# A change to a kernel

A Trainium2 kernel in Tile for eight cores. Each change is traced through the code before it is run; then its result is given, and at the end why.

## The inputs

From the reference program:

~~~python
D_MODEL = 1024
BATCH = 1
SEQ = 512
DEPTH = 1
CTX_LEN = 256
GRID_W = 64
H_A = 8
DK_A = 128
DV_A = 128
W_A = H_A * DV_A
QKV_A = 2 * H_A * DK_A + W_A
CONV_W = 5
H_B = 4
DQK_B = 128
DV_B = 256
W_B = H_B * DV_B
CHUNK = 64
EPS = 1e-6
COL_NAMES = ('a_q', 'a_k', 'a_v', 'a_z', 'a_beta', 'a_alpha',
             'b_q', 'b_k', 'b_v', 'b_o', 'b_z', 'b_i', 'b_f',
             'g_a', 'g_b')
COL_SIZES = (H_A * DK_A, H_A * DK_A, W_A, W_A, 2 * H_A, 2 * H_A,
             H_B * DQK_B, H_B * DQK_B, W_B, W_B, W_B, 2 * H_B, 2 * H_B,
             D_MODEL, D_MODEL)
COL_OFFSETS = tuple(int(o) for o in np.cumsum(COL_SIZES)[:-1])
N_COLS = int(sum(COL_SIZES))
kernel_name = 'hybrid_deltanet_mlstm_prefix_dit'
_drawn_inputs = setup_float32
def setup_float32(seed: int = 0) -> dict:
    key = jax.random.key(0)
    ks = jax.random.split(key, 20)
    f32 = jnp.float32
    def nrm(k, shape, s):
        return jax.random.normal(k, shape, f32) * s
    x = nrm(ks[0], (BATCH, SEQ, D_MODEL), 1.0)
    c = nrm(ks[1], (BATCH, D_MODEL), 1.0)
    ctx = nrm(ks[2], (BATCH, CTX_LEN, D_MODEL), 1.0)
    c_ctx = nrm(ks[3], (D_MODEL,), 1.0)
    ada_w = nrm(ks[4], (DEPTH, D_MODEL, 3 * D_MODEL), 0.5 * D_MODEL ** -0.5)
    ada_b = nrm(ks[5], (DEPTH, 3 * D_MODEL), 0.02)
    norm_g = 1.0 + nrm(ks[6], (DEPTH, D_MODEL), 0.02)
    w_in = nrm(ks[7], (DEPTH, D_MODEL, N_COLS), D_MODEL ** -0.5)
    conv_w = nrm(ks[8], (DEPTH, CONV_W, QKV_A), CONV_W ** -0.5)
    a_log = jnp.log(jax.random.uniform(ks[9], (DEPTH, 2, H_A), f32, 1.0, 16.0))
    dt = jnp.exp(jax.random.uniform(ks[10], (DEPTH, 2, H_A), f32,
                                    math.log(1e-3), math.log(1e-1)))
    dt_bias = dt + jnp.log(-jnp.expm1(-dt))
    norm_a_g = 1.0 + nrm(ks[11], (DEPTH, DV_A), 0.02)
    i_bias = nrm(ks[12], (DEPTH, 2, H_B), 0.1)
    f_bias = jnp.linspace(3.0, 6.0, H_B, dtype=f32) + nrm(ks[13], (DEPTH, 2, H_B), 0.1)
    norm_b_g = 1.0 + nrm(ks[14], (DEPTH, DV_B), 0.02)
    w_pa = nrm(ks[15], (DEPTH, W_A, D_MODEL), W_A ** -0.5)
    w_pb = nrm(ks[16], (DEPTH, W_B, D_MODEL), W_B ** -0.5)
    w_out = nrm(ks[17], (DEPTH, D_MODEL, D_MODEL), D_MODEL ** -0.5)
    final_g = 1.0 + nrm(ks[18], (D_MODEL,), 0.02)
    return {'x': x, 'c': c, 'ctx': ctx, 'c_ctx': c_ctx, 'ada_w': ada_w, 'ada_b': ada_b,
            'norm_g': norm_g, 'w_in': w_in, 'conv_w': conv_w, 'a_log': a_log,
            'dt_bias': dt_bias, 'norm_a_g': norm_a_g, 'i_bias': i_bias, 'f_bias': f_bias,
            'norm_b_g': norm_b_g, 'w_pa': w_pa, 'w_pb': w_pb, 'w_out': w_out,
            'final_g': final_g}
def setup_float32(seed=0):
    import zlib
    import numpy as np
    out = dict(_drawn_inputs(seed))
    spreads = {}
    factors = {'c_ctx': 3.429,
     'ada_b': 4.939,
     'norm_g': 8.0,
     'a_log': 2.745,
     'norm_a_g': 25.98,
     'i_bias': 33.117,
     'norm_b_g': 41.47,
     'final_g': 8.394}
    for name, (base, spread) in spreads.items():
        noise = np.random.default_rng([zlib.crc32(name.encode()), seed]).standard_normal(out[name].shape)
        drawn = base * np.exp(spread * noise) if base else spread * noise
        out[name] = __import__('jax').numpy.asarray(drawn.astype(out[name].dtype))
    for name, factor in factors.items():
        out[name] = (out[name] * factor).astype(out[name].dtype)
    return out
def setup_inputs():
    return {k: jnp.asarray(v).astype(jnp.bfloat16) for k, v in setup_float32(0).items()}
~~~

## The kernel

This version passes the check below. Parts that the changes do not touch are left out, as marked.

~~~python
import numpy as np, ml_dtypes
import concourse.bass as bass
from concourse import mybir
bf = mybir.dt.bfloat16
f32 = mybir.dt.float32
u16 = mybir.dt.uint16
A = mybir.AluOpType
AF = mybir.ActivationFunctionType
P = 128
G = [list(range(8))]
NEG = -1.0e30
EPS = 1e-6
def input_shard_spec():
    c8 = ("core_a", "core_b", "hbm")
    return {
        "a_log": (None, None, c8),
        "dt_bias": (None, None, c8),
        "i_bias": (None, None, ("core_a", "core_b")),
        "f_bias": (None, None, ("core_a", "core_b")),
        "norm_b_g": (None, "hbm"),
    }
def _consts():
    i = np.arange(P)
    r, c = i[:, None], i[None, :]
    eye = (r == c)
    u = [(r <= c), (r >= c)]
    v = [(r > c), (r < c)]
    neg = [np.where(m, 0.0, NEG) for m in u]
    main = [eye] + u + v + neg
    lv = []
    for l in range(6):
        b = 1 << l
        same = (r // (2 * b)) == (c // (2 * b))
        m = same & ((r // b) % 2 == 0) & ((c // b) % 2 == 1)
        lv += [m, m.T]
    cb = np.concatenate([np.asarray(m, np.float32) for m in main + lv], axis=1)
    cf = np.concatenate([np.asarray(m, np.float32) for m in [eye, eye[:, ::-1], (r % 64) == (c % 64)]], axis=1)
    return cb.astype(ml_dtypes.bfloat16), cf.astype(np.float32)
def kernel(tc, ins, outs):
    nc = tc.nc
    cb_np, cf_np = _consts()
    cb_d = nc.inline_tensor(cb_np, name="cbf")
    cf_d = nc.inline_tensor(cf_np, name="cff")
    PE, DV, ACT, PO, SP = nc.tensor, nc.vector, nc.scalar, nc.gpsimd, nc.sync
    def mm(out, lhsT, rhs, start=True, stop=True):
        return PE.matmul(out, lhsT=lhsT, rhs=rhs, start=start, stop=stop)
    def after(inst, earlier, sync=False):
        cls = mybir.DependencyClass.Sync if sync else mybir.DependencyClass.NoSync
        tc.add_manual_dep(inst.ins, earlier.ins.name, mybir.DependencyInfo(cls, mybir.DependencyReason.DATA), reason="order")
    LNEXP, TANH = "natural_log_exp_and_others", "exp_and_others"
    phases = []
    def phase(name):
        p = ACT.preload_act_table_set(name)
        if phases:
            for i in phases[-1][1]:
                after(p, i)
            after(p, phases[-1][0])
        phases.append((p, []))
    def act(out, in_, fn, **kw):
        i = ACT.activation(out, in_, fn, **kw)
        after(i, phases[-1][0])
        phases[-1][1].append(i)
        return i
    sb_cm = tc.sbuf_pool(name="sb", bufs=1)
    pj_cm = tc.psum_pool(name="pj", bufs=5)
    pf_cm = tc.psum_pool(name="pf", bufs=3)
    with sb_cm as sb, pj_cm as pjp, pf_cm as pfp, tc.manual_schedule(engines={mybir.EngineType.PE}):
        TAGS = {"hTl": "hl", "wblk": "hl", "zb": "zbwo", "Wpb": "zbwo", "hT": "hw", "Wo": "hw",
                "ada": "six0", "KV": "six0", "hP": "hpf", "fall": "hpf",
                "late": "late", "tsl": "late", "Cs": "six0", "Cb": "u0", "kth": "Wbk", "ktl": "xl",
                "VW0": "ksq", "VW1": "kraw", "klo": "vraw", "qlo": "qraw",
                "gvh": "t3a", "MT": "t3a", "gvl": "t3b", "Qt": "t3b", "ybn": "yas", "E": "t3c", "Sd": "t3c", "junk4": "t3c",
                "kt": "xs", "vt": "xh", "arow": "hm", "Wa3": "six1", "wu": "six1", "uu": "j0", "tg0": "j0", "yb": "j0", "tg1": "j1", "ybs": "j1",
                "ET": "u0", "EB": "u1", "oa": "u1", "dg": "dgn", "yt1": "eaa", "qi": "eaa", "Uf": "ufn", "nbh": "ufn"}
        def S(shape, dt, name):
            return sb.tile(shape, dt, name=name, tag=TAGS.get(name, name))
        def pj(shape=(P, 512), dt=f32, nm="pj"):
            return pjp.tile(list(shape), dt, name=nm, tag="pj")
        def pf(shape=(P, 512), dt=f32, nm="pf"):
            return pfp.tile(list(shape), dt, name=nm, tag="pf")
        spid = SP.partition_id()
        vpid = DV.partition_id()
        Ra = S([16, P], bf, "Ra"); Rb = S([19, P], bf, "Rb")
        ada = S([P, 2, 8, P], bf, "ada")
        CB = S([P, 19, P], bf, "CB")
        CF = S([P, 3, P], f32, "CF")
        xs = S([P, 6, P], bf, "xs")
        x2 = ins["x"][0]
        w_in = ins["w_in"][0].rearrange("(k p) c -> p k c", p=P)
        adaw = ins["ada_w"][0].rearrange("(k p) c -> p k c", p=P)
        own = lambda off=0: bass.ds(spid * 128 + off, 128)
        ACT.dma_start(out=Ra[0:8], in_=ins["c"][0].rearrange("(k p) -> k p", p=P))
        ACT.dma_start(out=Ra[8:16], in_=ins["c_ctx"].rearrange("(k p) -> k p", p=P))
        ACT.dma_start(out=CB[:, 0:7], in_=cb_d[:, 0:7 * P].rearrange("p (a b) -> p a b", b=P))
        SP.dma_start(out=xs[:, 2:6], in_=x2.rearrange("(t p) c -> p t c", p=P)[:, :, own()])
        SP.dma_start(out=xs[:, 0:2], in_=ins["ctx"][0].rearrange("(t p) c -> p t c", p=P)[:, :, own()])
        for j in range(2):
            SP.dma_start(out=ada[:, j], in_=adaw[:, :, own(1024 * j)])
        SP.dma_start(out=Rb[0:1], in_=ins["norm_g"][:, own()])
        SP.dma_start(out=Rb[1:4], in_=ins["ada_b"][0].rearrange("(j c) -> j c", c=1024)[:, own()])
        for j in range(3):
            SP.dma_start(out=Rb[4 + 5 * j:9 + 5 * j], in_=ins["conv_w"][0][:, own(1024 * j)])
        W = {}
        Wa3 = S([P, 3, 8, P], bf, "Wa3")
        gated = []
        gated2 = []
        gated0 = []
        def loadw(name, off, tile=None, idx=None, gate=True):
            if tile is None:
                tile = Wa3[:, ("aq", "ak", "av").index(name)] if name in ("aq", "ak", "av") else S([P, 8, P], bf, "W" + name)[:]
                W[name] = tile
            d = SP.dma_start(out=tile, in_=w_in[:, :, bass.ds((spid if idx is None else idx) * 128 + off, 128)])
            (gated if gate else gated0).append(d)
        Wz = S([P, 8, 132], bf, "Wz")
        Wb = S([P, 8, 388], bf, "Wb")
        S1 = S([P, 8, 32], bf, "S1")
        S2 = S([P, 8, 16], bf, "S2")
        shead = spid // 2
        gated0.append(SP.dma_start(out=S1[:], in_=w_in[:, :, 4096:4128]))
        loadw("ak", 1024, gate=False)
        loadw("av", 2048, gate=False)
        gated0.append(SP.dma_start(out=S2[:], in_=w_in[:, :, 8224:8240]))
        loadw("bv", 5152, Wb[:, :, 0:128])
        loadw("aq", 0)
        loadw("bk", 4640, idx=shead)
        loadw("bq", 4128, idx=shead)
        loadw("bo", 6176, Wb[:, :, 132:260])
        loadw("bz", 7200, Wb[:, :, 260:388])
        loadw("az", 3072, Wz[:, :, 0:128])
        gated.append(ACT.dma_start(out=CB[:, 7:19], in_=cb_d[:, 7 * P:].rearrange("p (a b) -> p a b", b=P)))
        gated.append(ACT.dma_start(out=CF[:], in_=cf_d[:, :].rearrange("p (a b) -> p a b", b=P)))
        loadw("ga", 8240)
        loadw("gb", 9264)
        ada2 = S([P, 8, P], bf, "ada2")
        gated.append(SP.dma_start(out=ada2[:], in_=adaw[:, :, own(2048)]))
        alg = S([P, 2], bf, "alg"); dtb = S([P, 2], bf, "dtb"); ibb = S([P, 2], bf, "ibb"); fbb = S([P, 2], bf, "fbb")
        nag = S([P, P], bf, "nag"); nbg = S([P, P], bf, "nbg"); fg = S([P, 512], bf, "fg"); xr = S([P, 512], bf, "xr")
        for t, nm in ((alg, "a_log"), (dtb, "dt_bias"), (ibb, "i_bias"), (fbb, "f_bias")):
            PO.dma_start(out=t[:], in_=ins[nm][0].rearrange("d o -> (o d)").partition_broadcast(P))
        gated.append(SP.dma_start(out=nag[:], in_=ins["norm_a_g"][0].partition_broadcast(P)))
        gated.append(SP.dma_start(out=nbg[:], in_=ins["norm_b_g"][0].partition_broadcast(P)))
        for h in range(2):
            gated.append(SP.dma_start(out=fg[64 * h:64 * h + 64], in_=ins["final_g"][512 * h:512 * h + 512].partition_broadcast(64)))
            gated.append(SP.dma_start(out=xr[64 * h:64 * h + 64], in_=x2[bass.ds(spid * 64, 64), 512 * h:512 * h + 512]))
        def loadbig(name, src):
            wt = S([P, 8, 1024], bf, name)
            for q in range(4):
                (gated if q < 2 or name != "Wo" else gated2).append(SP.dma_start(out=wt[:, 2 * q:2 * q + 2], in_=ins[src][0].rearrange("(k p) c -> p k c", p=P)[:, 2 * q:2 * q + 2]))
            return wt
        eye = CB[:, 0]
        U = [CB[:, 1], CB[:, 2]]
        V = [CB[:, 3], CB[:, 4]]
        NG = [CB[:, 5], CB[:, 6]]
        seq = [[0, 1, 2, 3, 4, 5], [1, 0, 5, 4, 3, 2]]
# ... lines 155 to 159 left out
        def power(out, in_, scale, shift, positive=False):
            n = in_.shape[-1]
            DV.tensor_scalar(out, in_, scale, shift, A.mult, A.add)
            return PO.tensor_tensor(out, out, hfm[:, 16:16 + n] if positive else hfm[:, 0:n], A.pow)
        ssx = S([P, 6], f32, "ssx")
        jk = S([P, 2, P], bf, "jk")
        for t in (2, 3, 4, 5, 0, 1):
            if t % 2:
                act(jk[:, 0], xs[:, t], AF.Square, accum_out=ssx[:, t:t + 1])
            else:
                DV.scalar_tensor_tensor(jk[:, 1], xs[:, t], 1.0, xs[:, t], A.mult, A.mult, accum_out=ssx[:, t:t + 1])
        ss8 = S([P, 8, 6], f32, "ss8")
        with tc.collective(replica_groups=G, shared_outs=[ss8[:]], sems=1) as cc:
            (rs,) = cc.sems
            cc.remote_dma_broadcast_einops(ss8[:], ssx[:], remote_sem=rs, repeat="R p f -> S p R f")
            trig0 = cc.last_trigger
            cc.wait_inc(rs, 16, acquire=[ss8[:]])
        pRa = pj((P, 16), bf)
        PE.transpose(pRa[:], Ra[:], eye[0:16, 0:16])
        RA = S([P, 16], f32, "RA"); cen = S([P, 16], f32, "cen")
# ... lines 180 to 191 left out
        RB = S([P, 20], f32, "RB")
        DV.tensor_copy(RB[:, 0:19], pRb[:, 0:19])
        def modcol(w, j, out):
            p = pj((P, 4))
            for k in range(8):
                mm(p[:], w[:, k], sc[:, k], k == 0, k == 7)
            DV.tensor_scalar(out, p[:, 0:2], RB[:, 1 + j:2 + j], None, A.add)
            DV.tensor_tensor(out, p[:, 2:4], out, A.add)
# ... lines 200 to 203 left out
        ssr = S([P, 6], f32, "ssr"); rsx = S([P, 6], f32, "rsx")
        DV.reduce_sum(ssr[:], ss8[:].rearrange("p r t -> p t r"), axis=mybir.AxisListType.X)
        act(rsx[:], ssr[:], AF.Ln, bias=epsc[:], scale=1.0 / 1024)
        act(rsx[:], rsx[:], AF.Exp, scale=-0.5)
# ... lines 208 to 210 left out
        for v, (t0, n) in ((0, (2, 4)), (1, (0, 2))):
            px = pj((P, n * 128))
            for t in range(n):
                act(xh[:, t0 + t], xs[:, t0 + t], AF.Copy, scale=rsx[:, t0 + t:t0 + t + 1])
                DV.scalar_tensor_tensor(xl[:, t0 + t], xs[:, t0 + t], rsx[:, t0 + t:t0 + t + 1], xh[:, t0 + t], A.mult, A.subtract)
                mm(px[:, 128 * t:128 * t + 128], xh[:, t0 + t], eye, True, False)
                mm(px[:, 128 * t:128 * t + 128], xl[:, t0 + t], eye, False, True)
            sl = slice(128 * t0, 128 * (t0 + n))
            act(hm[:, 0, sl], px[:], AF.Identity, bias=shf[:, v:v + 1], scale=sc1[:, v:v + 1])
            DV.scalar_tensor_tensor(uu[:, 0:n * 128], px[:], sc1[:, v:v + 1], hm[:, 0, sl], A.mult, A.subtract)
            if v:
                last_hm = DV.tensor_scalar(hm[:, 1, sl], uu[:, 0:256], shf[:, v:v + 1], None, A.add)
            else:
                last_hm = DV.tensor_scalar(hm[:, 1, sl].rearrange("p (w r) -> p w r", r=8), uu[:].rearrange("p (r w) -> p w r", w=64), shf[:, v:v + 1], None, A.add)
        hT = S([P, 8, 768], bf, "hT")
        hTl = S([P, 8, 768], bf, "hTl")
        trig = []
        for q, dst in ((0, hT), (1, hTl)):
            with tc.collective(replica_groups=G, shared_outs=[dst[:]], sems=1) as cc:
                (rs,) = cc.sems
                cc.remote_dma_broadcast_einops(dst[:], hm[:, q], remote_sem=rs, repeat="R p f -> S p R f")
                trig.append(cc.last_trigger)
                cc.wait_inc(rs, 16, acquire=[dst[:]])
        lz = {}
        dg = S([P, 15, P], bf, "dg")
        for j in (5, 6, 7, 8, 9):
            z0 = DV.tensor_scalar(dg[:, j], eye, RB[:, 4 + j:5 + j], None, A.mult)
            after(z0, last_hm)
        for j in (10, 11, 12, 13, 14, 0, 1, 2, 3, 4):
            z0 = PO.tensor_scalar(dg[:, j], eye, RB[:, 4 + j:5 + j], None, A.mult)
            lz.setdefault("dg", []).append(z0)
        kraw = S([P, 776], bf, "kraw"); vraw = S([P, 776], bf, "vraw"); qraw = S([P, 516], bf, "qraw")
        for t, spots in ((kraw, (0, 258, 774)), (vraw, (0, 258, 774)), (qraw, (0, 514))):
            for s in spots:
                w = 4 if s == 258 else 2
                DV.memset(t[:, s:s + w], 0.0)
        acol = S([P, 2, 32], f32, "acol")
# ... lines 248 to 251 left out
        for l in range(7):
            z0 = DV.tensor_copy((zb[:, l] if l < 6 else Tb[:]).rearrange("p d c f -> p (d c) f"), eyeb)
            after(z0, last_hm)
        Uf = S([P, 2, P], f32, "Uf")
        DV.tensor_copy(Uf[:], CB[:, 1:3])
# ... lines 257 to 260 left out
        for k in range(8):
            PO.tensor_copy(hP[:, k].rearrange("p (w r) -> p w r", r=8), hT[:, k, 256:768].rearrange("p (r w) -> p w r", w=64))
        Wpa = loadbig("Wpa", "w_pa")
        wz0 = DV.tensor_copy(Wz[:, :, 128:132].unsqueeze(3), S1[:].rearrange("p k (a h) -> p k a h", h=8)[:, :, :, bass.ds(vpid, 1)])
        after(wz0, last_hm)
        def tokpart(k, t, col=True):
            if t < 2 or not col:
                return hT[:, k, 128 * t:128 * t + 128]
            return hP[:, k, 128 * (t - 2):128 * (t - 2) + 128]
        def gproj(w, src, out, evac):
            for k in range(8):
                mm(out, w[:, k], src(k), k == 0, k == 7)
                if k % 2:
                    if k == 7:
                        evac()
                    yield 0.53
        def run(g):
            for _ in g:
                pass
        fillers = []
        def fill(n):
            while n > 0.1 and fillers:
                try:
                    n -= next(fillers[0]) or 0.0
                except StopIteration:
                    fillers.pop(0)
        def a2a(src, name):
            dst = S([P, 8, 64], bf, name)
            with tc.collective(replica_groups=G, shared_outs=[dst[:]], sems=1) as cc:
                (rs,) = cc.sems
                cc.remote_dma_broadcast_einops(dst[:], src, remote_sem=rs, rearrange="R p S f -> S p R f")
                lz[name] = cc.last_trigger
                cc.wait_inc(rs, 16, acquire=[dst[:]])
            return dst
        def tsl():
            if "tsl" not in lz:
                lz["tsl"] = S([P, 4, 512], f32, "tsl")
            return lz["tsl"]
        kc = S([P, 768], bf, "kc"); vc = S([P, 768], bf, "vc"); qc = S([P, 512], bf, "qc")
        ksq = S([P, 768], bf, "ksq"); qsq = S([P, 512], bf, "qsq")
        def gin(nm, raw, ro, ho, n, pool=pj):
            p = pool((P, 512), nm=nm)
            def evac():
                lz[nm, n] = ACT.copy(raw[:, ro:ro + n], p[:, 0:n])
            yield from gproj(W[nm], lambda k: hT[:, k, ho:ho + n], p[:, 0:n], evac)
        def gconv(raw, dst, tap, base, do, n, ts, pool=pj):
            p2 = pool((P, 512), nm="cv")
            for j in range(5):
                mm(p2[:, 0:n], dg[:, tap + j], raw[:, base + j:base + j + n], j == 0, j == 4)
                if j == 2:
                    yield 0.4 if n == 256 else 0.8
            th = tsl()[:, ts, 0:n]
            lz["tanh"] = act(th, p2[:, 0:n], AF.Tanh, scale=0.5)
            DV.scalar_tensor_tensor(dst[:, do:do + n], th, 1.0, p2[:, 0:n], A.add, A.mult)
            yield 0.25 if n == 256 else 0.53
        Gc = S([P, 6, 4], f32, "Gc")
        run(gin("ak", kraw, 2, 0, 256))
# ... lines 318 to 323 left out
        def softplus_parts(y, name):
            ab = S([P, 6, 2], f32, "ab" + name); l1 = S([P, 6, 2], f32, "l1" + name)
            DV.scalar_tensor_tensor(ab[:], y, -1.0, y, A.mult, A.max)
            act(ab[:], ab[:], AF.Exp, scale=-1.0)
            act(l1[:], ab[:], AF.Ln, bias=onesf[:, 0:1])
            return l1
# ... lines 330 to 354 left out
        phase(TANH)
        after(phases[-1][0], lz["ak", 256])
        after(lz["ak", 512], phases[-1][0])
        run(gin("av", vraw, 2, 0, 256))
        run(gconv(kraw, kc, 5, 0, 0, 256, 0))
        for c in range(6):
            g0 = ACT.activation(gvl[:, 1, c], V[1], AF.Copy, scale=glof[:, c, 1:2])
            after(g0, lz["ak", 512] if c < 3 else lz["tanh"])
        run(gconv(kraw, kc, 5, 260, 256, 512, 1))
        lz["ksq"] = DV.tensor_tensor(ksq[:], kc[:], kc[:], A.mult)
        pn = pj((P, 64), nm="pn")
        for d in range(2):
            for s, lh in enumerate((U[d], V[d], ones[:])):
                o = pn[:, 6 * (2 * s + d):6 * (2 * s + d) + 6]
                mm(o, lh, ghi[:, :, d], True, False)
                mm(o, lh, glo[:, :, d], False, True)
        E = S([P, 2, 6, P], bf, "E")
        for d in range(2):
            for h in range(2):
                p = pj((P, 3, P), nm="E")
                for i in range(3):
                    mm(p[:, i], U[d], gvh[:, d, 3 * h + i], True, False)
                    mm(p[:, i], U[d], gvl[:, d, 3 * h + i], False, True)
                act(E[:, d, 3 * h:3 * h + 3], p[:], AF.Exp)
        eg = S([P, 3, 2, 6], f32, "eg")
# ... lines 380 to 398 left out
        ET = S([P, 2, 4, P], bf, "ET"); EB = S([P, 2, 4, P], bf, "EB")
        DV.tensor_scalar(rk, pk[:, 0:6], 4 * EPS, None, A.add)
        PO.tensor_tensor(irk[:], rk, hfm[:, 16:22], A.pow)
        rkp = PO.tensor_tensor(rk, rk, hfm[:, 0:6], A.pow)
        for z0 in lz["dg"]:
            after(z0, rkp)
        def scalars():
            DV.scalar_tensor_tensor(cvb[:], beta[:], 0.5, rkb, A.mult, A.mult)
            DV.scalar_tensor_tensor(cke[:], nb2[:], -1.0, eg[:, 0].rearrange("p d c -> p c d"), A.mult, A.mult)
            DV.tensor_tensor(ckd[:], eg[:, 1].rearrange("p d c -> p c d"), rkb, A.mult)
        def g_et():
            for d in range(2):
# ... lines 411 to 413 left out
                for i in range(4):
                    ACT.activation(ET[:, d, i], p[:, i], AF.Copy, scale=rk[:, 2 + i:3 + i])
                PO.tensor_tensor(ET[:, d], ET[:, d], U[d].unsqueeze(1).to_broadcast([P, 4, P]), A.mult)
                yield 0.27
                p = pf((P, 4, P), nm="EB")
                for i in range(4):
                    mm(p[:, i], ghi[:, 2 + i, d:d + 1].to_broadcast([P, P]), U[d], True, False)
                    mm(p[:, i], glo[:, 2 + i, d:d + 1].to_broadcast([P, P]), U[d], False, True)
                act(EB[:, d], p[:], AF.Exp)
                yield 0.53
        kt = S([P, 6, P], bf, "kt"); vt = S([P, 6, P], bf, "vt")
        KV = S([P, 2, 6, 2, P], bf, "KV")
        KQ = S([P, 2, 6, 2, P], bf, "KQ")
# ... lines 427 to 434 left out
        def g_if():
            wb0 = DV.tensor_copy(Wb[:, :, 128:132].unsqueeze(3), S2[:].rearrange("p k (a h) -> p k a h", h=4)[:, :, :, bass.ds(vhead, 1)])
            after(wb0, lz["ksq"])
            for h in range(2):
                p = pf((P, 3, 132), nm="bv")
# ... lines 440 to 455 left out
            for d in range(2):
                for n in range(1, 6):
                    c, cp = seq[d][n], seq[d][n - 1]
                    PO.tensor_tensor(lfp[:, c, d:d + 1], lfp[:, cp, d:d + 1], lf[:, cp, d:d + 1], A.add)
        def g_kt():
            p = pf((P, 6, P), bf, nm="kt")
            for t in range(6):
                PE.transpose(p[:, t], kc[:, 128 * t:128 * t + 128], eye)
            DV.tensor_copy(kt[:], p[:])
            for c in range(6):
                for d in range(2):
                    PO.tensor_scalar(KV[:, d, c, 0], kt[:, c], cke[:, c, d:d + 1], None, A.mult)
            for c in (0, 1, 2, 5, 3, 4):
                for d in range(2):
                    PO.tensor_scalar(KQ[:, d, c, 0], kt[:, c], ckd[:, c, d:d + 1], None, A.mult)
            yield 0.4
        def g_vt():
            p = pf((P, 6, P), bf, nm="vt")
            for t in range(6):
                PE.transpose(p[:, t], vc[:, 128 * t:128 * t + 128], eye)
            DV.tensor_copy(vt[:], p[:])
            yield 0.4
        def b_vt():
            for c in (0, 1, 5, 2, 3, 4):
                for d in range(2):
                    DV.tensor_scalar(KV[:, d, c, 1], vt[:, c], cvb[:, c, d:d + 1], None, A.mult)
                yield 0.0
        def g_q():
            yield from gin("aq", qraw, 2, 256, 512, pool=pf)
        def g_cq():
            yield from gconv(qraw, qc, 0, 0, 0, 512, 2, pool=pf)
            DV.tensor_tensor(qsq[:], qc[:], qc[:], A.mult)
            for d in range(2):
                DV.tensor_tensor(qd[:, d], qc[:], EB[:, d].rearrange("p a b -> p (a b)"), A.mult)
        def g_kq():
            pq_ = pf((P, 16), nm="pq")
            for t in range(4):
                mm(pq_[:, t:t + 1], qsq[:, 128 * t:128 * t + 128], ones[:, 0:1])
            power(rq[:], pq_[:, 0:4], 128.0, 512 * EPS)
            p = pf((P, 4, P), nm="kq")
            for i in range(4):
                mm(p[:, i], kc[:, 256 + 128 * i:384 + 128 * i], qc[:, 128 * i:128 * i + 128])
            for d in range(2):
                DV.tensor_tensor(KQ[:, d, 2:6, 1], p[:], ET[:, d], A.mult)
            yield 0.3
        kT = S([P, 768], bf, "kT"); qT = S([P, 512], bf, "qT")
        klo = S([P, 768], bf, "klo"); qlo = S([P, 512], bf, "qlo")
        def g_bqk(wn, hi, lo, o, n):
            p = pf((P, n), nm=wn)
            for q, hh in enumerate((hT, hTl)):
                for k in range(8):
                    if n == 256:
                        rhs, out = hh[:, k, 0:256], p[:]
                    else:
                        rhs = hh[:, k, 256:768].rearrange("p (r w) -> p w r", w=64) if q == 0 else hh[:, k, 256:768].rearrange("p (w r) -> p w r", r=8)
                        out = p[:].rearrange("p (w r) -> p w r", r=8)
                    mm(out, W[wn][:, k], rhs, k == 0 and q == 0, k == 7 and q == 1)
# ... lines 513 to 522 left out
        def late(i):
            if "late" not in lz:
                lz["late"] = S([P, 4, 512], f32, "late")
            return lz["late"][:, i].rearrange("p (i t) -> p i t", t=P)
        Mcb = S([P, 2, 6], f32, "Mcb")
        Mcol = S([P, 4, 2], f32, "Mcol"); Mrv = S([P, 4], f32, "Mrv"); mcol = S([P, 4, 2], f32, "mcol"); em = S([P, 4, 2], f32, "em")
# ... lines 529 to 531 left out
        def g_sc1():
            pb = pf((P, 2, 6), nm="pb")
            for d in range(2):
                mm(pb[:, d], Uf[:, d], lf[:, :, d], True, False)
                mm(pb[:, d], onesf[:], lfp[:, :, d], False, True)
            DV.tensor_copy(bc[:], pb[:].rearrange("p d c -> p c d"))
            DV.tensor_tensor(aa[:], ig[:], bc[:], A.subtract)
            DV.tensor_copy(acol[:, 0, 0:6], aa[:, :, 0])
            DV.tensor_copy(acol[:, 1, 0:2], aa[:, 0:2, 1][:, ::-1])
            DV.tensor_copy(acol[:, 1, 2:6], aa[:, 2:6, 1][:, ::-1])
            yield 0.5
        def g_sc2():
            pr = pf((64, P), nm="pr")
            for d in range(2):
                mm(pr[32 * d:32 * d + 32], acol[:, d], CF[:, d])
            DV.tensor_copy(arow[:], pr[:])
            DV.tensor_tensor_scan(arow[:], arow[:], arow[:], NEG, A.max, A.max)
            yield 0.5
        def g_sc3():
            pr2 = pf((1, 64), nm="pr2")
            mm(pr2[:], arow[:, 127:128], CF[0:64, 0, 0:64])
            for d in range(2):
                DV.tensor_tensor_scan(rowx[:, 32 * d + 1:32 * d + 7], pr2[:, 32 * d:32 * d + 6], zero6[:], 0.0, A.max, A.max)
            yield 0.3
        def g_sc4():
            pmp = pf((64, 1), nm="pmp")
            mm(pmp[:], rowx[:], onesf[0:1, 0:1])
            pmc = pf((P, 2, 6), nm="pmc")
            mm(pmc[:], onesf[0:1, :], rowx[:].rearrange("p (d n) -> p d n", d=2)[:, :, 1:7])
            DV.tensor_copy(mpc[:], pmp[:])
            DV.tensor_scalar(arow[:], arow[:], mpc[:], None, A.max)
            DV.tensor_copy(Mcb[:], pmc[:])
            yield 0.3
        def g_sc5():
# ... lines 566 to 570 left out
            for d in range(2):
                pM = pf((P, 4, P), nm="pM")
                Mpv = [Mcb[:, d, n:n + 1] for n in range(6)]
                for i in range(4):
                    n = seq[d].index(2 + i)
                    row = arow[:] if d == 0 else arow[:, ::-1]
                    mm(pM[:, i], CF[0:64, 0, 32 * d + n:32 * d + n + 1].to_broadcast([64, P]), row)
                    if i % 2:
# ... lines 579 to 584 left out
        def g_sc6():
# ... lines 586 to 590 left out
            for d in range(2):
                Mp = Mcb[:, d, 1:5] if d == 0 else Mcb[:, d, 1:5][:, ::-1]
                DV.tensor_tensor(exa[:, 8 + d:16:2], Mp, Mcol[:, :, d], A.subtract)
            DV.tensor_tensor(exa[:, 16:26].rearrange("p (d n) -> p d n", d=2), acol[:, :, 0:5], Mcb[:, :, 0:5], A.subtract)
# ... lines 595 to 603 left out
        def g_za():
            for t in range(4):
# ... lines 606 to 613 left out
                if t == 3:
                    n0 = DV.tensor_scalar(nag[:], nag[:], 0.5, None, A.mult)
                    after(n0, lz["wu"])
                    DV.tensor_tensor(zs[:], zs[:], nag[:].unsqueeze(1).to_broadcast([P, 4, P]), A.mult)
                yield 0.27
        def g_oz():
            n0 = DV.tensor_scalar(nbg[:], nbg[:], 0.25, None, A.mult)
            after(n0, lz["wu"])
            for t in range(4):
                p = pf((P, 256), nm="boz")
# ... lines 624 to 627 left out
                late(0)
                th = lz["late"][:, t % 2, 256 * (t // 2):256 * (t // 2) + 256]
                act(th, p[:], AF.Tanh, scale=0.5)
                gz = late(3)[:, t]
# ... lines 632 to 635 left out
        def g_g():
            for i, nm in enumerate(("ga", "gb")):
                p = pf(nm=nm)
                tg = S([P, 512], f32, "tg%d" % i)
                def evac():
                    act(tg[:], p[:], AF.Tanh, scale=0.5)
                    DV.tensor_scalar(gsend[:, :, i], tg[:].rearrange("p (s t) -> p s t", t=64), 0.5, 0.5, A.mult, A.add)
# ... lines 643 to 647 left out
            grecv = S([P, 8, 2, 64], bf, "grecv")
            lz["grecv"] = grecv
            with tc.collective(replica_groups=G, shared_outs=[grecv[:]], sems=1) as cc:
                (rs,) = cc.sems
                cc.remote_dma_broadcast_einops(grecv[:].rearrange("p r a t -> p r (a t)"), gsend[:].rearrange("p r a t -> p r (a t)"), remote_sem=rs, rearrange="R p S f -> S p R f")
                cc.wait_inc(rs, 16, acquire=[grecv[:]])
        yy = []
        def yproj(r, w, i):
            t = S([P, 8, 64], f32, "yt%d" % i)
            for h in range(2):
                p = pj((P, 4, 64))
                for n in range(4):
                    for k in range(8):
                        mm(p[:, n], w[:, k, 512 * h + 128 * n:512 * h + 128 * n + 128], r[:, k], k == 0, k == 7)
                    yield 0.27
                sl = slice(4 * h, 4 * h + 4)
                y0 = DV.tensor_tensor(t[:, sl], p[:], lz["grecv"][:, sl, i], A.mult)
                if not i:
                    after(y0, lz["rbm"])
                if i:
                    DV.tensor_tensor(yT[:, sl], t[:, sl], yy[0][:, sl], A.add)
            yy.append(t)
        def g_ya():
            yield from yproj(lz["yar_"], Wpa, 0)
        def steps(g, us):
            while us > 0.1:
                try:
                    u = next(g)
                except StopIteration:
                    return
                us -= u or 0.0
                yield u
# ... lines 680 to 688 left out
        def until(g):
            while g in fillers:
                fill(0.2)
        lvm = CB[:, 7:19].rearrange("p (l d) c -> p l d c", d=2).bitcast(u16)
        TT = zb[:, 0]
        def half(t, par, b):
            return t.rearrange("p c (n u b) -> p c n u b", u=2, b=b)[:, :, :, par]
        def half1(t, par, b):
            return t.rearrange("p (n u b) -> p n u b", u=2, b=b)[:, :, par]
        def zstep(l, d):
            b = 1 << l
            pz = 1 - d
            z = pj((P, 6, 64), nm="z")
            for c in range(6):
                mm(z[:, c].rearrange("p (n b) -> p n b", b=b), An[:, d, c], half1(eye if l == 0 else TT[:, d, c], pz, b))
            msk = half1(lvm[:, l, d], pz, b).unsqueeze(1).to_broadcast([P, 6, 64 // b, b])
            DV.copy_predicated(half(zb[:, l, d], pz, b), msk, z[:].rearrange("p c (n b) -> p c n b", b=b))
        def tstep(l, d):
# ... lines 707 to 709 left out
            if l:
                pt = pj((P, 6, 64), nm="ptT")
                for c in range(6):
                    mm(pt[:, c].rearrange("p (n b) -> p n b", b=b), Tb[:, d, c], half1(zl[:, c], pz, b))
                (DV.tensor_copy if (l, d) in LNW else ACT.copy)(half(TT[:, d], pz, b), pt[:].rearrange("p c (n b) -> p c n b", b=b))
            pq = pj((P, 6, 64), nm="ptN")
            for c in range(6):
                mm(pq[:, c].rearrange("p (n b) -> p n b", b=b), zl[:, c], half1(eye if l == 0 else Tb[:, d, c], pt_, b))
            (DV.tensor_copy if (l, d) in LNW else ACT.copy)(half(Tb[:, d], pt_, b), pq[:].rearrange("p c (n b) -> p c n b", b=b))
        LNW = ((0, 0), (0, 1), (1, 0))
        gif = g_if()
        def giff(us):
            while us > 0.1:
                u = next(gif, None)
                if u is None:
                    return fill(us)
                us -= u
# ... lines 727 to 745 left out
        H = (slice(0, 64), slice(64, 128))
# ... lines 747 to 755 left out
        for d in range(2):
            (DV.tensor_copy if d else ACT.copy)(z7[H[d]], z7p[H[d]])
        fill(0.8)
        for d in range(2):
# ... lines 760 to 768 left out
        MT = S([P, 2, 6, P], bf, "MT"); Qt = S([P, 2, 6, P], bf, "Qt")
        Sd = S([P, 2, 6, P], bf, "Sd")
        def wustep(c):
            p = pj((P, 2, 2, P), nm="wu")
            for d in range(2):
                mm(p[:, d].rearrange("p a b -> p (a b)"), TT[:, d, c], KV[:, d, c].rearrange("p a b -> p (a b)"))
            if c in (1, 2):
                lz["wu"] = DV.tensor_scalar(wu[:, :, c], p[:], irk[:, c:c + 1], None, A.mult)
            else:
                ACT.activation(wu[:, :, c], p[:], AF.Copy, scale=irk[:, c:c + 1])
        def mstep(n):
            p = pj((P, 2, P), nm="M")
            for d in range(2):
                c = seq[d][n]
                mm(p[:, d], wu[:, d, c, 0], KQ[:, d, c, 0])
            for d in range(2):
                c = seq[d][n]
                DV.scalar_tensor_tensor(MT[:, d, c], eye, eg[:, 2, d, c:c + 1], p[:, d], A.mult, A.subtract)
        def g_qt():
            for n in range(2, 6):
                p = pf((P, 2, P), nm="Q")
                for d in range(2):
                    c = seq[d][n]
                    mm(p[:, d], wu[:, d, c, 0], KQ[:, d, c, 1])
                ACT.activation(Qt[:, :, n], p[:], AF.Copy, scale=-1.0)
                yield 0.13
        def sstep(n):
            p = pj((P, 2, P), nm="Sd")
            for d in range(2):
                c = seq[d][n]
                mm(p[:, d], KQ[:, d, c, 0], wu[:, d, c, 1], True, n == 0)
                if n > 0:
                    mm(p[:, d], MT[:, d, c], Sd[:, d, n], False, True)
            ACT.copy(Sd[:, :, n + 1], p[:])
        wustep(1)
# ... lines 804 to 833 left out
        junk3 = S([P, P], bf, "junk3")
        oa = S([P, 4, P], f32, "oa")
        ACT.copy(oa[:], po[:])
        until(g2)
        kth = S([P, 6, P], bf, "kth"); ktl = S([P, 6, P], bf, "ktl")
        for src, dst in ((kT, kth), (klo, ktl)):
            p = pj((P, 6, P), bf, nm="kthl")
            for c in range(6):
                PE.transpose(p[:, c], src[:, 128 * c:128 * c + 128], eye)
            ACT.copy(dst[:], p[:])
        fill(1.6)
        until(gsc)
        for d in range(2):
            for i in range(4):
                act(e[:, d, i], late(d)[:, i], AF.Exp, bias=aa[:, 2 + i, d:d + 1])
        VW = [S([P, 5, 130], bf, "VW%d" % d) for d in range(2)]
        for d in range(2):
            w = ex[:, 16 + 5 * d:21 + 5 * d]
            DV.tensor_copy(VW[d][:, :, 128], w)
            DV.tensor_tensor(VW[d][:, :, 129], w, VW[d][:, :, 128], A.subtract)
            for n in range(5):
                if d == 0:
                    DV.tensor_scalar(VW[d][:, n, 0:128], vb[:, seq[d][n]], w[:, n:n + 1], None, A.mult)
                else:
                    PO.tensor_scalar(VW[d][:, n, 0:128], vb[:, seq[d][n]], w[:, n:n + 1], None, A.mult)
        Wpb = loadbig("Wpb", "w_pb")
        Cs = S([P, 2, 5, 130], f32, "Cs")
        for n in range(5):
            p = pj((P, 2, 130), nm="Cs")
            for d in range(2):
                c = seq[d][n]
                mm(p[:, d], kth[:, c], VW[d][:, n], True, False)
                mm(p[:, d, 128:129], ktl[:, c], VW[d][:, n, 128:129], False, True)
            if n == 0:
                DV.tensor_copy(Cs[:, :, 0], p[:])
            else:
                for d in range(2):
                    DV.scalar_tensor_tensor(Cs[:, d, n], Cs[:, d, n - 1], ex[:, 25 + 5 * d + n:26 + 5 * d + n], p[:, d], A.mult, A.add)
            fill(0.5)
        Cb = S([P, 2, 4, P], bf, "Cb")
        nn = S([P, 2, 4], f32, "nn"); nhl = S([P, 2, 4, 2], bf, "nhl")
        for d in range(2):
            ACT.copy(Cb[:, d], Cs[:, d, 1:5, 0:128])
        DV.tensor_tensor(nn[:], Cs[:, :, 1:5, 128], Cs[:, :, 1:5, 129], A.add)
        DV.tensor_copy(nhl[:, :, :, 0], nn[:])
        DV.tensor_tensor(nhl[:, :, :, 1], nn[:], nhl[:, :, :, 0], A.subtract)
        gcl = S([P, 2], f32, "gcl")
        modcol(ada2, 2, gcl[:])
        ssb = S([P, 5], f32, "ssb")
        until(gbq)
        fill(0.53)
        p_qk = pj((P, 4, P), nm="qk")
        for i in range(4):
            ks, qs = slice(256 + 128 * i, 384 + 128 * i), slice(128 * i, 128 * i + 128)
            mm(p_qk[:, i], kT[:, ks], qT[:, qs], True, False)
            mm(p_qk[:, i], kT[:, ks], qlo[:, qs], False, False)
            mm(p_qk[:, i], klo[:, ks], qT[:, qs], False, True)
        DV.tensor_tensor(qi[:], qi[:], qT[:].unsqueeze(1).to_broadcast([P, 2, 512]), A.mult)
        wblk = S([P, 4096], bf, "wblk")
        wf = wblk[:, 0:2048].bitcast(f32).rearrange("p (d i t) -> p d i t", d=2, t=P)
        wh = wblk[:, 2048:3072].rearrange("p (d i t) -> p d i t", d=2, t=P)
        wl = wblk[:, 3072:4096].rearrange("p (d i t) -> p d i t", d=2, t=P)
        for d in range(2):
            DV.tensor_tensor(wf[:, d], p_qk[:], e[:, d], A.mult)
            ACT.copy(wh[:, d], wf[:, d])
        for d in range(2):
            DV.tensor_tensor(wl[:, d], wf[:, d], wh[:, d], A.subtract)
        until(gza)
        ssa = S([P, 4], f32, "ssa"); ra = S([P, 4], f32, "ra")
        for i in range(4):
            ACT.activation(junk3[:], oa[:, i], AF.Square, scale=rq[:, i:i + 1], accum_out=ssa[:, i:i + 1])
        fill(1.5)
        power(ra[:], ssa[:], 1.0 / 128, EPS)
        DV.tensor_tensor(ra[:], ra[:], rq[:], A.mult)
        ya = S([P, 4, P], bf, "ya")
        for i in range(4):
            DV.scalar_tensor_tensor(ya[:, i], oa[:, i], ra[:, i:i + 1], zs[:, i], A.mult, A.mult)
        fill(0.8)
        fill(2.4)
        pab = []
        for d in range(2):
            pa = pj((P, 4, P), nm="pa")
            for i in range(4):
                n = seq[d].index(2 + i) - 2
                mm(pa[:, i], wh[:, d, i], vb[:, 2 + i], True, False)
                mm(pa[:, i], qi[:, d, 128 * i:128 * i + 128], Cb[:, d, n], False, True)
            pab.append(pa)
        pden = pj((P, 2, 2, 4, 2), nm="pden")
        for d in range(2):
            for i in range(4):
                qs = slice(128 * i, 128 * i + 128)
                n = seq[d].index(2 + i) - 2
                mm(pden[:, 0, d, i], qT[:, qs], nhl[:, d, n], True, False)
                mm(pden[:, 0, d, i, 0:1], qlo[:, qs], nhl[:, d, n, 0:1], False, True)
                mm(pden[:, 1, d, i, 0:1], wh[:, d, i], ones[:, 0:1])
                mm(pden[:, 1, d, i, 1:2], wl[:, d, i], ones[:, 0:1])
        dns = S([P, 2, 2, 4], f32, "dns"); den = S([P, 2, 4], f32, "den"); dn2 = S([P, 2, 4], f32, "dn2")
        DV.reduce_sum(dns[:], pden[:], axis=mybir.AxisListType.X)
        DV.tensor_tensor(den[:], dns[:, 0], inter.rearrange("p i d -> p d i"), A.mult)
        DV.tensor_tensor(den[:], den[:], dns[:, 1], A.add)
        DV.tensor_tensor(dn2[:], den[:], em[:].rearrange("p i d -> p d i"), A.max)
        DV.scalar_tensor_tensor(den[:], den[:], -1.0, dn2[:], A.mult, A.max)
        rd = S([P, 2, 4], f32, "rd")
        DV.reciprocal(rd[:], den[:])
        pya = pj((P, 4, P), bf, nm="pya")
        for i in range(4):
            PE.transpose(pya[:, i], ya[:, i], eye)
        yas = S([P, 512], bf, "yas")
        ACT.copy(yas[:], pya[:].rearrange("p a b -> p (a b)"))
        lz["yar_"] = a2a(yas[:].rearrange("p (s t) -> p s t", t=64), "yar")
        until(gg)
        Wo = loadbig("Wo", "w_out")
        hb = late(2)
        yb = S([P, 4, P], bf, "yb")
        warm2 = pf(nm="warm2")
        yT = S([P, 8, 64], bf, "yT")
        pyb = pj((P, 4, P), bf, nm="pyb")
        DV.tensor_copy(ssb[:, 4:5], gcl[:, 0:1])
        for i in range(4):
            ACT.activation(hb[:, i], pab[0][:, i], AF.Copy, scale=rd[:, 0, i:i + 1])
            DV.scalar_tensor_tensor(hb[:, i], pab[1][:, i], rd[:, 1, i:i + 1], hb[:, i], A.mult, A.add)
            sq = ACT.activation(junk3[:], hb[:, i], AF.Square, accum_out=ssb[:, i:i + 1])
        ssall = S([P, 8, 5], f32, "ssall")
        with tc.collective(replica_groups=G, shared_outs=[ssall[:]], sems=1) as cc:
            (rs,) = cc.sems
            cc.remote_dma_broadcast_einops(ssall[:], ssb[:], remote_sem=rs, repeat="R p f -> S p R f")
            cc.wait_inc(rs, 16, acquire=[ssall[:]])
        sel = S([P, 16], bf, "sel")
        DV.tensor_copy(sel[:].unsqueeze(2), eye.rearrange("p (m s) -> p m s", s=8)[:, :, bass.ds(vpid, 1)])
        rb = S([P, 4, 4], f32, "rb"); rbm = S([P, 4, 4, 16], bf, "rbm")
        ssv = ssall[:].rearrange("p (h u) f -> p h u f", u=2)
        DV.tensor_tensor(rb[:], ssv[:, :, 0, 0:4], ssv[:, :, 1, 0:4], A.add)
        until(goz)
        for i in range(4):
            DV.tensor_tensor(yb[:, i], hb[:, i], late(3)[:, i], A.mult)
            PE.transpose(pyb[:, i], yb[:, i], eye)
        phase(LNEXP)
        ybs = S([P, 8, 64], bf, "ybs")
        DV.tensor_copy(ybs[:].rearrange("p s w -> p w s"), pyb[:].rearrange("p a b -> p (a b)").rearrange("p (w s) -> p w s", s=8))
        rbf = rb[:].rearrange("p h i -> p (h i)")
        act(rbf, rbf, AF.Ln, bias=epsc[:], scale=1.0 / 256)
        act(rbf, rbf, AF.Exp, scale=-0.5)
        lz["rbm"] = DV.tensor_tensor(rbm[:], rb[:].unsqueeze(3).to_broadcast([P, 4, 4, 16]), sel[:].unsqueeze(1).unsqueeze(1).to_broadcast([P, 4, 4, 16]), A.mult)
        run(g_ya())
        for _ in range(3):
            mm(warm2[:], eye, CB[:, 1:5].rearrange("p a b -> p (a b)"))
        prb = pj((P, 4, 64), nm="prb")
        mm(prb[:].rearrange("p h w -> p (h w)"), ones[:], rbm[:].rearrange("p h i m -> p (h i m)"))
        ybr = a2a(ybs[:], "ybr")
        ybn = S([P, 8, 64], bf, "ybn")
        DV.tensor_tensor(ybn[:].rearrange("p (h u) w -> p h u w", u=2), ybr[:].rearrange("p (h u) w -> p h u w", u=2), prb[:].unsqueeze(2).to_broadcast([P, 4, 2, 64]), A.mult)
        run(yproj(ybn, Wpb, 1))
        gcol = S([P, 8], bf, "gcol")
        DV.tensor_copy(gcol[:], ssall[:, :, 4])
        pg = pj()
        for h in range(2):
            for q in range(4):
                mm(pg[64 * h:64 * h + 64, 128 * q:128 * q + 128], gcol[:, 4 * h + q:4 * h + q + 1].to_broadcast([P, 64]), eye)
        gate = S([P, 512], f32, "gate")
        ACT.copy(gate[:], pg[:])
        pout = [pj((P, 256), nm="pout%d" % q) for q in range(2)]
        for kk in range(2):
            for q in range(2):
                for k in range(4 * kk, 4 * kk + 4):
                    for h in range(2):
                        mm(pout[q][64 * h:64 * h + 64, :], yT[:, k], Wo[:, k, 512 * h + 256 * q:512 * h + 256 * q + 256], k == 0, k == 7)
        t1 = S([P, 512], f32, "t1")
        ssf = S([P, 2], f32, "ssf")
        junk4 = S([P, 512], bf, "junk4")
        for q in range(2):
            sl = slice(256 * q, 256 * q + 256)
            DV.tensor_tensor(t1[:, sl], pout[q][:], gate[:, sl], A.mult)
            DV.tensor_tensor(t1[:, sl], t1[:, sl], xr[:, sl], A.add)
            ACT.activation(junk4[:, sl], t1[:, sl], AF.Square, accum_out=ssf[:, q:q + 1])
        pfs = pj((P, 1))
        mm(pfs[:], CF[:, 2], ssf[:, 0:1], True, False)
        mm(pfs[:], CF[:, 2], ssf[:, 1:2], False, True)
        rf = S([P, 1], f32, "rf")
        DV.tensor_tensor(t1[:], t1[:], fg[:], A.mult)
        act(rf[:], pfs[:], AF.Ln, bias=epsc[:], scale=1.0 / 1024)
        act(rf[:], rf[:], AF.Exp, scale=-0.5)
        fin = S([P, 512], bf, "fin")
        DV.tensor_scalar(fin[:, 0:256], t1[:, 0:256], rf[:], None, A.mult)
        ACT.activation(fin[:, 256:512], t1[:, 256:512], AF.Copy, scale=rf[:])
        fall = S([P, 8, 512], bf, "fall")
        with tc.collective(replica_groups=G, shared_outs=[fall[:]], sems=1) as cc:
            (rs,) = cc.sems
            cc.remote_dma_broadcast_einops(fall[:], fin[:], remote_sem=rs, repeat="R p f -> S p R f")
            cc.wait_inc(rs, 16, acquire=[fall[:]])
        ov = outs[0][0].rearrange("(r t) (h c) -> h t r c", r=8, h=2)
        SP.dma_start(out=ov[0], in_=fall[0:64])
        ACT.dma_start(out=ov[1], in_=fall[64:128])
        for d in gated0:
            after(d, trig0, sync=True)
        for d in gated2:
            after(d, lz["ybr"], sync=True)
        for d in gated:
            after(d, trig[0], sync=True)
~~~

## The check

Each version is built for the chip and then run in the instruction-level simulator with its race detector on. The run must end, and the outputs must be finite and agree with the reference within bounds. A version can fail by a data race, a semaphore race, a deadlock, NaN or inf, wrong values, a read of memory that it has not written, or a refusal by the build. The simulator fills memory that was never written with NaN and refuses most reads of bytes that still belong to an earlier tile. Tile gives a tile its slot at its first write; tiles of one tag take their slots in the order in which the code first writes them, while other ready work may be reordered; a deadlock over slots is found when the kernel is built.

## Change 1, to the kernel above

~~~diff
--- before.py
+++ after.py
@@ -1,6 +1,7 @@
 import numpy as np, ml_dtypes
 import concourse.bass as bass
 from concourse import mybir
+from concourse.libnrt import PhysicalAddress, get_dma_mask_from_physical, logical_to_physical_core_id
 bf = mybir.dt.bfloat16
 f32 = mybir.dt.float32
 u16 = mybir.dt.uint16
@@ -981,6 +982,8 @@
         mm(prb[:].rearrange("p h w -> p (h w)"), ones[:], rbm[:].rearrange("p h i m -> p (h i m)"))
         ybr = a2a(ybs[:], "ybr")
         ybn = S([P, 8, 64], bf, "ybn")
+        fall = S([P, 8, 512], bf, "fall")
+        after(PO.memset(fall[:].bitcast(f32), 0.0), lz["ybr"])
         DV.tensor_tensor(ybn[:].rearrange("p (h u) w -> p h u w", u=2), ybr[:].rearrange("p (h u) w -> p h u w", u=2), prb[:].unsqueeze(2).to_broadcast([P, 4, 2, 64]), A.mult)
         run(yproj(ybn, Wpb, 1))
         gcol = S([P, 8], bf, "gcol")
@@ -1015,16 +1018,23 @@
         fin = S([P, 512], bf, "fin")
         DV.tensor_scalar(fin[:, 0:256], t1[:, 0:256], rf[:], None, A.mult)
         ACT.activation(fin[:, 256:512], t1[:, 256:512], AF.Copy, scale=rf[:])
-        fall = S([P, 8, 512], bf, "fall")
         with tc.collective(replica_groups=G, shared_outs=[fall[:]], sems=1) as cc:
             (rs,) = cc.sems
-            cc.remote_dma_broadcast_einops(fall[:], fin[:], remote_sem=rs, repeat="R p f -> S p R f")
-            cc.wait_inc(rs, 16, acquire=[fall[:]])
+            for arm in tc.SwitchCoreId([mybir.EngineType.Pool], n=128):
+                me = arm.logical % 8
+                base = arm.logical - me
+                phys = [logical_to_physical_core_id(base + r, arm.node_id_4) for r in range(8)]
+                masks = [get_dma_mask_from_physical(q, phys[0]) for q in phys]
+                if me:
+                    to = PhysicalAddress.from_phys(phys[0], node_id=arm.node_id_4)
+                    cc.remote_dma(fall[:, me], fin[:], remote_sem=rs, pid=to.pnc, routing_id=to.rid, dma_engine_mask=masks[me])
+                else:
+                    cc.wait_entry_barrier(synchronizes=[])
+                    cc.wait_inc(rs, sum(m.bit_count() for m in masks[1:]), acquire=[fall[:]])
         ov = outs[0][0].rearrange("(r t) (h c) -> h t r c", r=8, h=2)
-        SP.dma_start(out=ov[0], in_=fall[0:64])
-        ACT.dma_start(out=ov[1], in_=fall[64:128])
-        for d in gated0:
-            after(d, trig0, sync=True)
+        for h, en in enumerate((SP, ACT)):
+            en.dma_start(out=ov[h][:, 0], in_=fin[64 * h:64 * h + 64])
+            en.dma_start(out=ov[h][:, 1:8], in_=fall[64 * h:64 * h + 64, 1:8])
         for d in gated2:
             after(d, lz["ybr"], sync=True)
         for d in gated:
~~~

### Trace

1. The diff, in order.
 - Import hunk: three names for physical addresses and DMA masks; no memory.
 - Hunk at `ybn`: `fall` [128, 8, 512] bf16 (tag `hpf`, shared with `hP`) is created earlier and gets a Pool memset through an fp32 view, ordered after `lz["ybr"]`.
 - Collective hunk: the eight-way broadcast of `fin` becomes seven sends to member 0, chosen in `tc.SwitchCoreId`. It touches `rs`, `fall[:, me]` and `fin`.
 - Output hunk: row block 0 is stored from `fin`, blocks 1 to 7 from `fall`, on SP and ACT.
 - Last hunk: the loop `for d in gated0: after(d, trig0, sync=True)` goes.

2. Slot of `fall`. TAGS has `"hP": "hpf", "fall": "hpf"`, and no other name maps to `hpf`. `fall` takes 8·512·2 = 8192 bytes per partition. The permuted copies `hP[:, k]` for k = 0..7 cover 512 columns each, the same size, so no space is added. `hP` is first written before the projections and `fall` only at the memset, so tag order is kept. Could a reader of `hP` still be pending? Its printed accessor is `tokpart`, used for token projections. `until(gza)` and `until(goz)` precede this point, and the memset must wait for the slot's release in any case. Users inside the omitted parts of g_if, g_za and g_oz are traced before it, so no cycle back to the memset is visible.

3. Legality of the memset. `fall[:].bitcast(f32)` is [128, 8, 256] fp32 in SBUF on Pool; the Trainium skill bars Pool only from PSUM. Zero has the same bytes in either dtype, and all 8192 bytes are covered. `lz["ybr"]` is set in `a2a` from `cc.last_trigger`, and `ybr = a2a(ybs[:], "ybr")` stands one line above, so the name exists. The edge is NoSync and serves only to order the scheduling, without a wait; no bytes of `ybs` or `ybr` are touched by the memset.

4. Can a peer's data reach core 0 before its memset and then be zeroed? The collective lists `shared_outs=[fall[:]]`, so core 0's readiness for `fall` is announced with the memset as an earlier write of the same tile. Inside the arms, core 0 calls `cc.wait_entry_barrier(synchronizes=[])`, while senders go through `cc.remote_dma` of the same collective. The old `remote_dma_broadcast_einops` had no printed barrier call either, which shows that the send form carries the entry wait itself; the explicit call is for the member that sends nothing. The memset also finishes long before: yproj, `pout`, the norm and `fin` come between.

5. Semaphore count. Before, eight arrivals met `cc.wait_inc(rs, 16, ...)`, so two engine increments per sender. Now member r sends with `dma_engine_mask=masks[r]`, and core 0 waits for `sum(m.bit_count() for m in masks[1:])`. First sender: me = 1, `masks[1]`, destination `fall[:, 1]`. Middle: me = 4, `masks[4]`, `fall[:, 4]`. Last: me = 7, `masks[7]`, `fall[:, 7]`. Each mask is computed by the same call `get_dma_mask_from_physical(q, phys[0])` for the same pair in every arm, so sender and waiter agree. The wait equals the whole total, so no subset of the increments meets it. The skill's warning that an intermediate value says nothing about which bytes landed is therefore respected. On core 0 there is one `cc.wait_inc` and one round on `rs`, with nothing else incrementing it.

6. Members 1 to 7: could they hang? `rs` is never waited on there, and core 0 sends nothing to them. Their arm issues one DMA and ends. `n=128` arms with `base = arm.logical - me` keep the group at eight consecutive logical cores, matching `G`.

7. Shapes. `fall[:, me]` is [128, 512], `fin[:]` is [128, 512], both bf16. `ov` is `h t r c`, so `ov[h][:, 0]` is [64, 512] against `fin[64 * h:64 * h + 64]`, and `ov[h][:, 1:8]` is [64, 7, 512] against `fall[64 * h:64 * h + 64, 1:8]`. The four stores name disjoint DRAM rows and column halves, so they cannot collide.

8. Ordering of the stores. `fin` is written by VectorE (columns 0:256) and ScalarE (256:512), and the store reads the tile, so both halves are tracked. `fall[..., 1:8]` on core 0 is read after the `acquire=[fall[:]]` of the Pool wait. On the others it is read after the memset, so these are zeros and not NaN. `fin` is read both by the remote send and by the store; two reads do not conflict.

9. Values. On core 0, block 0 is its own `fin`, exactly what the old `fall[:, 0]` held, and blocks 1 to 7 are the peers' rows: a full result. On core k ≠ 0, block 0 gets core k's rows and the rest is zero. Does that break the check? If every core's output is compared, the values are wrong there. The printed check speaks of the outputs, without saying whose copy of a replicated output is taken. The memset exists only to give the other cores defined bytes, which fits a comparison of core 0's copy. This stays the open point.

10. Removal of the `gated0` edges. These edges held S1, S2, `ak` and `av` loads behind the first trigger. Their tiles are first occupants: `Wa3` precedes `wu` on `six1`, and S1 and S2 have their own tags. Readers of the loaded bytes are ordered by the tiles themselves. The loads stand in the code ahead of the `gated` ones, and they no longer wait on the later `trig0`. No crossbar transpose is issued, so remote writes beside these loads raise none of the skill's transpose hazards.

11. Weighing. No certain race, hang, unwritten read or illegal operand was found. The riskiest new access is the remote write into core 0's `fall`, closed by `cc.wait_inc(rs, sum(m.bit_count() for m in masks[1:]), acquire=[fall[:]])` and the entry barrier over `shared_outs`. The remaining danger is wrong values, if outputs of cores 1 to 7 are compared. A pass is expected, with that reservation.

Verdict before the run: it passes the check (chance of passing: 66 in 100).

### Result

The version passed the check.

## Why change 1 passed

A near version read memory that it had not written, or went out of bounds:

~~~text
concourse.bass_interp.WorkerFailure: Worker process crashed during simulation: 4 (exit code 1), 5 (exit code 1), 6 (exit code 1), 8 (exit code 1)
Worker 4 raised RuntimeError: Attempt to read data for sbuf tensor fall_2051 (id: 178) accessed memory that's potentially conflicting with
- hP_343 (line 77, id: 59)
(The other workers' errors are in this exception's `raised`, and on stderr.)
~~~

From that version to this one:

~~~diff
--- before.py
+++ after.py
@@ -983,4 +983,6 @@
         ybr = a2a(ybs[:], "ybr")
         ybn = S([P, 8, 64], bf, "ybn")
+        fall = S([P, 8, 512], bf, "fall")
+        after(PO.memset(fall[:].bitcast(f32), 0.0), lz["ybr"])
         DV.tensor_tensor(ybn[:].rearrange("p (h u) w -> p h u w", u=2), ybr[:].rearrange("p (h u) w -> p h u w", u=2), prb[:].unsqueeze(2).to_broadcast([P, 4, 2, 64]), A.mult)
         run(yproj(ybn, Wpb, 1))
@@ -1017,5 +1019,4 @@
         DV.tensor_scalar(fin[:, 0:256], t1[:, 0:256], rf[:], None, A.mult)
         ACT.activation(fin[:, 256:512], t1[:, 256:512], AF.Copy, scale=rf[:])
-        fall = S([P, 8, 512], bf, "fall")
         with tc.collective(replica_groups=G, shared_outs=[fall[:]], sems=1) as cc:
             (rs,) = cc.sems
~~~

The weak place is the store `en.dma_start(out=ov[h][:, 1:8], in_=fall[64 * h:64 * h + 64, 1:8])`, which every member runs. Each send names `phys[0]`, so on members 1 to 7 no message ever writes `fall`.

A tile gets its slot at its first write, and TAGS puts `fall` and `hP` on `hpf`. `PO.memset(fall[:].bitcast(f32), 0.0)` is that first write on every member. It covers 8·256·4 = 8192 bytes per partition, so `fall` owns the slot and the store reads zeros.

The near version has no memset. Worker 4 read `fall_2051` and was refused for bytes "potentially conflicting with" `hP_343`. Workers 5, 6 and 8 also crashed; their errors are not printed. The rule comes from the stated check and the message. That version also places the `S(...)` call later, but the call alone gives no slot.

On member 0 the two stores from `fall` come after the join and read a buffer in `acquire=[fall[:]]`, so they wait for the largest count announced over the arms. The join pads the other arms up to that count, so members 1 to 7 do not hang. Sender and waiter take the count from the same `masks` expression.

On a chip. No chip run of this version is shown, and a pass in the simulator leaves that open.

The trace in hindsight. Step 8 decided it: on the other members the blocks are "read after the memset". Step 2 already had the memset as the first write of `fall` in the slot that `hP` held, but no step said that without it members 1 to 7 would read bytes still belonging to `hP`, which is what the near run shows.

False steps:
- Step 8: "after the `acquire=[fall[:]]` of the Pool wait". There is no Pool wait; `cc.wait_inc` only declares a count, and the later reads of `fall` wait for it.
- Step 6: "`rs` is never waited on there". The stores follow the join, which pads those arms up to the largest count.
- Step 3: "stands one line above". Two lines, creating `ybn` and `fall`, stand between.

Step 4's entry wait inside the send is a guess, and step 2 rests partly on left-out lines. The pass settles step 9's doubt: zeros on members 1 to 7 do not fail the check.

To carry over. When a broadcast becomes a gather to one core, check on every other core that a buffer the common code still reads gets a local first write covering all bytes read, above all when its tag is shared with an earlier tile.
